# A change to a kernel

A Trainium2 kernel in Tile. Each change is traced through the code before it is run; then its result is given, and at the end why.

## The inputs

From the reference program:

~~~python
D_MODEL = 1024
BATCH = 1
SEQ = 256
DEPTH = 2
N_A_LAYERS = (DEPTH + 1) // 2
N_B_LAYERS = DEPTH - N_A_LAYERS
HEAD_DIM = 64
MEM_HEADS = 4
MEM_WIDTH = MEM_HEADS * HEAD_DIM
PRIMARY_WIDTH = D_MODEL - MEM_WIDTH
B_HEADS = PRIMARY_WIDTH // HEAD_DIM
CONV_CH = PRIMARY_WIDTH
CONV_WIDTH = 31
D_FF = 256 * ((8 * D_MODEL // 3 + 255) // 256)
MOBA_BLOCK = 256
MOBA_TOPK = 3
Q_CHUNK = 16
ROPE_THETA = 500000.0
ROPE_DIM = HEAD_DIM // 4
EPS = 1e-6
kernel_name = 'conformer_conv_moba_yoco_hybrid'
_drawn_inputs = setup_inputs
def setup_inputs(seed: int = 0) -> dict:
    key = jax.random.key(seed)
    it = iter(jax.random.split(key, 64))
    def w(shape, fan_in):
        return jax.random.normal(next(it), shape, jnp.float32) * fan_in ** -0.5
    def gain(shape):
        return 1.0 + 0.01 * jax.random.normal(next(it), shape, jnp.float32)
    def bias(shape):
        return 0.01 * jax.random.normal(next(it), shape, jnp.float32)
    x = jax.random.normal(next(it), (BATCH, SEQ, D_MODEL), jnp.float32)
    mem = jax.random.normal(next(it), (BATCH, 256, D_MODEL), jnp.float32)
    offsets = jax.random.randint(next(it), (BATCH, 1), 0, 8192, dtype=jnp.int32)
    positions = (offsets + jnp.arange(SEQ, dtype=jnp.int32)[None, :]).astype(jnp.int32)
    return {
        'x': x, 'mem': mem, 'positions': positions,
        'ffn1_norm_g': gain((DEPTH, D_MODEL)),
        'ffn1_w_gate': w((DEPTH, D_MODEL, D_FF), D_MODEL),
        'ffn1_w_up': w((DEPTH, D_MODEL, D_FF), D_MODEL),
        'ffn1_w_down': w((DEPTH, D_FF, D_MODEL), D_FF),
        'mix_norm_g': gain((DEPTH, D_MODEL)),
        'mem_norm_g': gain((DEPTH, D_MODEL)),
        'w_mem_kv': w((DEPTH, D_MODEL, 2 * MEM_WIDTH), D_MODEL),
        'mem_q_norm_g': gain((DEPTH, HEAD_DIM)),
        'mem_k_norm_g': gain((DEPTH, HEAD_DIM)),
        'w_o': w((DEPTH, PRIMARY_WIDTH + MEM_WIDTH, D_MODEL), PRIMARY_WIDTH + MEM_WIDTH),
        'ffn2_norm_g': gain((DEPTH, D_MODEL)),
        'ffn2_w_gate': w((DEPTH, D_MODEL, D_FF), D_MODEL),
        'ffn2_w_up': w((DEPTH, D_MODEL, D_FF), D_MODEL),
        'ffn2_w_down': w((DEPTH, D_FF, D_MODEL), D_FF),
        'a_w_in': w((N_A_LAYERS, D_MODEL, 2 * CONV_CH + MEM_WIDTH), D_MODEL),
        'a_dw_kernel': w((N_A_LAYERS, CONV_WIDTH, 1, CONV_CH), CONV_WIDTH),
        'a_dw_bias': bias((N_A_LAYERS, CONV_CH)),
        'a_ln_g': gain((N_A_LAYERS, CONV_CH)),
        'a_ln_b': bias((N_A_LAYERS, CONV_CH)),
        'kv_norm_g': gain((D_MODEL,)),
        'w_kv': w((D_MODEL, 2 * PRIMARY_WIDTH), D_MODEL),
        'k_norm_g': gain((HEAD_DIM,)),
        'b_w_in': w((N_B_LAYERS, D_MODEL, PRIMARY_WIDTH + MEM_WIDTH), D_MODEL),
        'b_q_norm_g': gain((N_B_LAYERS, HEAD_DIM)),
    }
def setup_inputs(seed=0):
    import zlib
    import numpy as np
    out = dict(_drawn_inputs(seed))
    spreads = {}
    factors = {'ffn1_norm_g': 8.0,
     'mix_norm_g': 8.0,
     'mem_norm_g': 8.0,
     'mem_q_norm_g': 8.0,
     'mem_k_norm_g': 8.0,
     'ffn2_norm_g': 8.0,
     'a_dw_bias': 35.936,
     'a_ln_g': 64.0,
     'a_ln_b': 64.0,
     'kv_norm_g': 34.272,
     'k_norm_g': 35.813,
     'b_q_norm_g': 38.359}
    for name, (base, spread) in spreads.items():
        noise = np.random.default_rng([zlib.crc32(name.encode()), seed]).standard_normal(out[name].shape)
        drawn = base * np.exp(spread * noise) if base else spread * noise
        out[name] = __import__('jax').numpy.asarray(drawn.astype(out[name].dtype))
    for name, factor in factors.items():
        out[name] = (out[name] * factor).astype(out[name].dtype)
    return out
~~~

## The kernel

This version passes the check below.

~~~python
from contextlib import ExitStack
import numpy as np
import concourse.bass as bass
import concourse.tile as tile
from concourse import mybir
from concourse._compat import with_exitstack
F32 = mybir.dt.float32
F32R = mybir.dt.float32r
BF16 = mybir.dt.bfloat16
I32 = mybir.dt.int32
AF = mybir.ActivationFunctionType
ALU = mybir.AluOpType
AX = mybir.AxisListType
P = 128
DM = 1024
KD = DM // P
SEQ = 256
NT = SEQ // P
DFF = 2816
KF = DFF // P
HD = 64
MEM_HEADS = 4
MW = MEM_HEADS * HD
PW = DM - MW
BH = PW // HD
NPAIR = BH // 2
CC = PW // P
TAPS = 31
PAD = TAPS - 1
ROT = 16
HALF = ROT // 2
EPS = 1e-6
SCALE = HD ** -0.5
CH = 2048
HC = 1024
NEG = -1e30
SPLIT_CHUNKS = 2
DVE_TAPS = (12, 31, 0, 31, 16, 4)
POOL_TAPS = (19, 0, 31, 0, 15, 0)
PE_TAPS = TAPS - DVE_TAPS[-1] - POOL_TAPS[-1]
MEM_AT = 7
LO_POOL = 4
Q_AT = 6
INV_FREQ = [float.fromhex(h) for h in (
    "0x1.0000000000000p+0", "0x1.8d27600000000p-3", "0x1.3411900000000p-5", "0x1.ddee9e0000000p-8",
    "0x1.72ba420000000p-10", "0x1.1f91f00000000p-12", "0x1.be21880000000p-15", "0x1.5a0f4e0000000p-17")]
TWO_PI = 6.283185307179586
PI_1 = 6.28125
PI_2 = 0.0019340515136718750
PI_3 = TWO_PI - PI_1 - PI_2
ROUND = 12582912.0
V_FFN1, V_MIX, V_MEM, V_FFN2, V_KV = 0, 16, 32, 48, 64
V_TAP = 72
V_CB = V_TAP + CC * TAPS
V_LG = V_CB + CC
V_LB = V_LG + CC
NV = V_LB + CC
TAP_PE = V_TAP + CC * TAPS - PE_TAPS
G_MQ, G_MK, G_K, G_Q = 0, 2, 4, 5
NG = 6
C_ID, C_MASK, C_FREQ = 0, P, 2 * P
NCONST = 2 * P + HALF
@with_exitstack
def tile_kernel(ctx: ExitStack, tc: tile.TileContext, w, xT, memT, pos, vec, hg, const, out):
    nc = tc.nc
    cp = ctx.enter_context(tc.tile_pool(name="cp", bufs=1))
    wp = ctx.enter_context(tc.tile_pool(name="wp", bufs=3))
    yp = ctx.enter_context(tc.tile_pool(name="yp", bufs=2))
    tp = ctx.enter_context(tc.tile_pool(name="tp", bufs=2))
    ps = ctx.enter_context(tc.tile_pool(name="ps", bufs=2, space=bass.MemoryType.PSUM))
    cst = cp.tile([P, NCONST], F32, name="cst")
    vt = cp.tile([P, NV], F32, name="vt")
    gt = cp.tile([P, NG * HD], F32, name="gt")
    pt = cp.tile([P, NT], I32, name="pt")
    x = cp.tile([P, KD, SEQ], F32, name="x")
    mT = cp.tile([P, KD, SEQ], F32, name="mT", tag="t8k")
    ident = cst[:, C_ID:C_ID + P]
    nc.scalar.dma_start(vt[:, :V_TAP], vec[:, :V_TAP])
    raw0 = wp.tile([P, CH], F32, name="raw0", tag="raw", bufs=3)
    nc.sync.dma_start(x[:, :2], xT[:, :2])
    nc.sync.dma_start(raw0[:, :HC // 2], w[0][:, :HC // 2])
    nc.sync.dma_start(x[:, 2:4], xT[:, 2:4])
    nc.sync.dma_start(raw0[:, HC // 2:HC], w[0][:, HC // 2:HC])
    nc.sync.dma_start(x[:, 4:6], xT[:, 4:6])
    nc.sync.dma_start(x[:, 6:], xT[:, 6:])
    nc.sync.dma_start(raw0[:, HC:], w[0][:, HC:])
    nc.scalar.dma_start(cst, const)
    onec = cp.tile([P, 1], F32, name="onec")
    nc.vector.memset(onec, 1.0 / DM)
    onel = cp.tile([P, 1], F32, name="onel")
    nc.vector.memset(onel, 1.0 / PW)
    onem = cp.tile([P, P], F32, name="onem")
    nc.vector.memset(onem, 1.0 / PW)
    mhalf = cp.tile([P, 16], F32, name="mhalf")
    nc.vector.memset(mhalf, -0.5)
    state = {"chunk": 0, "half": 0, "raw": None, "order": False, "last": None}
    def behind(i, other):
        tc.add_manual_dep(i.ins, other.ins.name,
                          mybir.DependencyInfo(mybir.DependencyClass.NoSync, mybir.DependencyReason.DATA),
                          reason="issue order")
    def in_order(i):
        if state["order"] and state["last"] is not None:
            behind(i, state["last"])
        state["last"] = i
    def mmul(*a, **k):
        i = nc.tensor.matmul(*a, **k)
        in_order(i)
        return i
    def transp(*a, **k):
        in_order(nc.tensor.transpose(*a, **k))
    def load_chunk(n):
        if n == 0:
            return raw0
        raw = wp.tile([P, CH], F32, name=f"raw{n}", tag="raw", bufs=3)
        if n < 3:
            nc.sync.dma_start(raw[:, :HC], w[n][:, :HC])
            state["sync"] = nc.sync.dma_start(raw[:, HC:], w[n][:, HC:])
        else:
            state["sync"] = nc.sync.dma_start(raw, w[n])
        return raw
    def raw_chunk():
        assert state["half"] == 0
        state["chunk"] += 1
        return load_chunk(state["chunk"] - 1)
    def half_chunk(lo_after=None):
        n, h = state["chunk"], state["half"]
        if h == 0:
            state["raw"] = load_chunk(n)
        raw = state["raw"][:, h * HC:(h + 1) * HC]
        wh = wp.tile([P, HC], F32R, name=f"wh{n}_{h}", tag="wh", bufs=4)
        wl = wp.tile([P, HC], F32R, name=f"wl{n}_{h}", tag="wl", bufs=4)
        q = HC // 2 if n == 0 and h == 0 else HC
        for c in range(0, HC, q):
            s = slice(c, c + q)
            state["act"] = nc.scalar.activation(wh[:, s], raw[:, s], AF.Copy)
            if lo_after is None:
                state["dve"] = nc.vector.tensor_tensor(wl[:, s], raw[:, s], wh[:, s].bitcast(F32), op=ALU.subtract)
        if lo_after is None:
            pass
        else:
            behind(nc.gpsimd.tensor_tensor(wl, raw, wh.bitcast(F32), op=ALU.subtract), lo_after)
        state["chunk"], state["half"] = (n, 1) if h == 0 else (n + 1, 0)
        return wh, wl
    def tiles_of(n_half, n_lo=0, lo_after=None):
        for n in range(n_half):
            wh, wl = half_chunk(lo_after if n < n_lo else None)
            for i in range(8):
                yield wh[:, i * P:(i + 1) * P], wl[:, i * P:(i + 1) * P]
    def mm3(o, wt, yh, yl, k, first, last):
        h, l = wt
        mmul(o, h, yh[:, k], start=first, stop=False)
        mmul(o, h, yl[:, k], start=False, stop=False)
        mmul(o, l, yh[:, k], start=False, stop=last)
    def mm_group(o, y):
        for k, wt in enumerate(tiles_of(1)):
            mm3(o[:, :SEQ], wt, y[0], y[1], k, k == 0, k == KD - 1)
    def mm3_tok(o, wh, wl, yh, yl, t, k, n, first, last):
        s = slice(t * P, (t + 1) * P)
        c = slice(k % 4 * n, (k % 4 + 1) * n)
        mmul(o, yh[:, k, s], wh[:, c], start=first, stop=False)
        mmul(o, yh[:, k, s], wl[:, c], start=False, stop=False)
        mmul(o, yl[:, k, s], wh[:, c], start=False, stop=last)
    def psum(name, tag="mm", bufs=4):
        return ps.tile([P, 512], F32, name=name, tag=tag, bufs=bufs)
    def y_tiles(name):
        return (yp.tile([P, KD, SEQ], F32R, name=name + "h", tag="yh"),
                yp.tile([P, KD, SEQ], F32R, name=name + "l", tag="yl"))
    def y_both(name):
        return y_tiles(name) + (yp.tile([P, KD, SEQ], F32, name=name + "w", tag="yl"),)
    def scaled_split(y, src, k, g):
        if len(y) == 3:
            yh, yl, yw = y
            nc.scalar.activation(yw[:, k], src, AF.Copy, scale=vt[:, g + k:g + k + 1])
            nc.scalar.activation(yh[:, k], yw[:, k], AF.Copy)
            nc.vector.tensor_tensor(yl[:, k], yw[:, k], yh[:, k].bitcast(F32), op=ALU.subtract)
            return
        yh, yl = y
        nc.scalar.activation(yh[:, k], src, AF.Copy, scale=vt[:, g + k:g + k + 1])
        nc.vector.scalar_tensor_tensor(yl[:, k], src, vt[:, g + k:g + k + 1], yh[:, k].bitcast(F32),
                                       op0=ALU.mult, op1=ALU.subtract)
    def square_sum(name, acc, src, first):
        if first:
            nc.scalar.activation(acc, src, AF.Square)
        else:
            sq = tp.tile([P, SEQ], F32, name=name, tag="sq")
            nc.scalar.activation(sq, src, AF.Square)
            nc.gpsimd.tensor_tensor(acc, acc, sq, op=ALU.add)
    def rstd_cols(name, acc):
        pr = psum(name + "p", "aux", 2)
        for i in range(NT):
            mmul(pr[:, i:i + 1], acc[:, i * P:(i + 1) * P], onec, start=True, stop=True)
        v = tp.tile([P, NT], F32, name=name + "v", tag="rv")
        nc.vector.tensor_scalar(v, pr[:, :NT], EPS, None, op0=ALU.add)
        r = tp.tile([P, NT], F32, name=name, tag="rc", bufs=3)
        nc.gpsimd.tensor_tensor(r, v, mhalf[:, :NT], op=ALU.pow)
        return r
    def bcast_rows(name, r):
        pb = psum(name + "p", "aux", 2)
        for i in range(NT):
            transp(pb[:, i * P:(i + 1) * P], r[:, i:i + 1].to_broadcast([P, P]), ident)
        rb = tp.tile([P, SEQ], F32, name=name, tag="rb")
        nc.vector.tensor_copy(rb, pb[:, :SEQ])
        return rb
    def norm_stats(name, acc):
        r = rstd_cols(name + "r", acc)
        return r, bcast_rows(name + "b", r)
    def new_acc(name):
        return tp.tile([P, SEQ], F32, name=name, tag="acc")
    def ffn(name, y, acc, nexts, store=False, both=False, hook=None):
        yh, yl = y
        hh = cp.tile([P, KF, SEQ], F32R, name=name + "hh", tag="hh")
        hl = cp.tile([P, KF, SEQ], F32R, name=name + "hl", tag="hl")
        rb = None
        for j in range(KF):
            if hook and j > 1:
                with tc.issue_after(state["act"].ins), tc.issue_after(state["dve"].ins), \
                        tc.issue_after(state["sync"].ins):
                    hook(j)
            pg, pu = psum(f"{name}g{j}"), psum(f"{name}u{j}")
            for o in (pg, pu):
                mm_group(o, y)
                if acc is None:
                    acc = new_acc(name + "acc0")
                    with tc.issue_after(state["act"].ins):
                        for k in range(KD):
                            square_sum(f"{name}q0{k}", acc, x[:, k], k == 0)
            if rb is None:
                _, rb = norm_stats(name + "n", acc)
            g = tp.tile([P, SEQ], F32, name=f"{name}gs{j}", tag="g")
            nc.vector.tensor_tensor(g, pg[:, :SEQ], rb, op=ALU.mult)
            s = tp.tile([P, SEQ], F32, name=f"{name}s{j}", tag="s")
            nc.scalar.activation(s, g, AF.Silu)
            h = tp.tile([P, SEQ], F32, name=f"{name}h{j}", tag="h")
            nc.vector.tensor_tensor(h, pu[:, :SEQ], s, op=ALU.mult)
            nc.scalar.activation(hh[:, j], h, AF.Copy)
            nc.vector.tensor_tensor(hl[:, j], h, hh[:, j].bitcast(F32), op=ALU.subtract)
        ys = [(y_both if both else y_tiles)(f"{name}y{i}") for i in range(len(nexts))]
        acc = new_acc(name + "acc")
        it = tiles_of(KD * KF // 8)
        for m in range(KD):
            po = psum(f"{name}o{m}")
            for k in range(KF):
                mm3(po[:, :SEQ], next(it), hh, hl, k, k == 0, k == KF - 1)
            d = tp.tile([P, SEQ], F32, name=f"{name}d{m}", tag="g")
            nc.vector.scalar_tensor_tensor(d, po[:, :SEQ], 0.5, rb, op0=ALU.mult, op1=ALU.mult)
            nc.vector.tensor_tensor(x[:, m], d, x[:, m], op=ALU.add)
            if store:
                nc.sync.dma_start(out[m], x[:, m])
                continue
            for yy, g in zip(ys, nexts):
                scaled_split(yy, x[:, m], m, g)
            square_sum(f"{name}q{m}", acc, x[:, m], m == 0)
        return ys, acc
    def heads_norm(name, t, n):
        sq = tp.tile([P, MW], F32, name=name + "q", tag="sq")
        nc.scalar.activation(sq[:, :n * HD], t, AF.Square)
        ms = tp.tile([P, 4], F32, name=name + "m", tag="ms")
        nc.vector.tensor_reduce(ms[:, :n], sq[:, :n * HD].rearrange("p (h d) -> p h d", d=HD), axis=AX.X, op=ALU.add)
        return ms
    def rope(name, q3, t):
        n = q3.shape[1]
        a = tp.tile([P, 4, ROT], F32, name=name + "a", tag="ra")
        b = tp.tile([P, 4, ROT], F32, name=name + "b", tag="rbb")
        nc.vector.tensor_tensor(a[:, :n], q3[:, :, :ROT], cosT[:, t, None, :].to_broadcast([P, n, ROT]), op=ALU.mult)
        nc.vector.tensor_tensor(b[:, :n, :HALF], q3[:, :, HALF:ROT],
                                sinT[:, t, None, :HALF].to_broadcast([P, n, HALF]), op=ALU.mult)
        nc.vector.tensor_tensor(b[:, :n, HALF:], q3[:, :, :HALF],
                                sinT[:, t, None, HALF:].to_broadcast([P, n, HALF]), op=ALU.mult)
        nc.vector.tensor_tensor(q3[:, :, :ROT], a[:, :n], b[:, :n], op=ALU.add)
    def gain_b(g, n):
        return gt[:, None, g * HD:(g + 1) * HD].to_broadcast([P, n, HD])
    def to_heads_T(name, src, dst, pair0, t):
        pp = psum(name, "aux", 2)
        for i in range(2):
            transp(pp[:, i * P:(i + 1) * P], src[:, i * P:(i + 1) * P], ident)
        nc.scalar.activation(dst[:, pair0:pair0 + 2, t * P:(t + 1) * P],
                             pp[:, :2 * P].rearrange("p (a b) -> p a b", a=2), AF.Copy)
    def proj_tok(name, y, use):
        os_ = [psum(f"{name}{t}") for t in range(NT)]
        if len(y) == 3:
            raw = raw_chunk()
            for k in range(KD):
                for t in range(NT):
                    mmul(os_[t][:, :MW], y[2][:, k, t * P:(t + 1) * P], raw[:, k * MW:(k + 1) * MW],
                                     start=k == 0, stop=k == KD - 1)
            for t in range(NT):
                use(t, os_[t][:, :MW])
            return
        yh, yl = y[:2]
        for k in range(KD):
            if k % 4 == 0:
                wh, wl = half_chunk()
            for t in range(NT):
                mm3_tok(os_[t][:, :MW], wh, wl, yh, yl, t, k, MW, k == 0, k == KD - 1)
        for t in range(NT):
            use(t, os_[t][:, :MW])
    def keys(name, y, r, g, dst, pair0, rot):
        def use(t, o):
            tt = tp.tile([P, MW], F32, name=f"{name}t{t}", tag="tok")
            nc.scalar.activation(tt, o, AF.Copy, scale=r[:, t:t + 1])
            ms = heads_norm(f"{name}s{t}", tt, 4)
            v = tp.tile([P, 4], F32, name=f"{name}v{t}", tag="hv")
            nc.vector.tensor_scalar(v, ms, 1.0 / HD, EPS, op0=ALU.mult, op1=ALU.add)
            rk = tp.tile([P, 4], F32, name=f"{name}r{t}", tag="hr")
            nc.gpsimd.tensor_tensor(rk, v, mhalf[:, :4], op=ALU.pow)
            t3 = tt.rearrange("p (h d) -> p h d", d=HD)
            nc.vector.tensor_tensor(t3, t3, rk[:, :, None].to_broadcast([P, 4, HD]), op=ALU.mult)
            nc.gpsimd.tensor_tensor(t3, t3, gain_b(g, 4), op=ALU.mult)
            if rot:
                rope(f"{name}o{t}", t3, t)
            to_heads_T(f"{name}p{t}", tt, dst, pair0, t)
        proj_tok(name + "k", y, use)
    def values(name, y, r, dst, col0):
        def use(t, o):
            nc.scalar.activation(dst[:, t, col0:col0 + MW], o, AF.Copy, scale=r[:, t:t + 1])
        proj_tok(name + "v", y, use)
    def queries(name, y, r, g, dst, pair0, cdst, head0, rot, defer=None):
        def use(t, o):
            ms = heads_norm(f"{name}s{t}", o, 4)
            qg = tp.tile([P, MW], F32, name=f"{name}t{t}", tag="tok")
            q3 = qg.rearrange("p (h d) -> p h d", d=HD)
            nc.vector.tensor_tensor(q3, o.rearrange("p (h d) -> p h d", d=HD), gain_b(g, 4), op=ALU.mult)
            r2 = tp.tile([P, 1], F32, name=f"{name}r2{t}", tag="r2")
            nc.vector.tensor_scalar(r2, r[:, t:t + 1], r[:, t:t + 1], 1.0 / HD, op0=ALU.mult, op1=ALU.mult)
            v = tp.tile([P, 4], F32, name=f"{name}v{t}", tag="hv")
            nc.vector.tensor_scalar(v, ms, r2, EPS, op0=ALU.mult, op1=ALU.add)
            rq = tp.tile([P, 4], F32, name=f"{name}r{t}", tag="hr")
            nc.gpsimd.tensor_tensor(rq, v, mhalf[:, :4], op=ALU.pow)
            nc.vector.tensor_scalar(cdst[:, head0:head0 + 4, t], rq, r[:, t:t + 1], SCALE, op0=ALU.mult, op1=ALU.mult)
            if rot:
                rope(f"{name}o{t}", q3, t)
            def turn():
                to_heads_T(f"{name}p{t}", qg, dst, pair0, t)
            if defer is None:
                turn()
            else:
                defer.append(turn)
        proj_tok(name + "q", y, use)
    def attend_pair(name, qT, cq, head0, kT, v, vcol0, pair, cat, kc, causal):
        po = {}
        def steps(e):
            hs = slice(e * HD, (e + 1) * HD)
            h = head0 + e
            S = psum(f"{name}s{e}", "sc", 2)
            if causal:
                spans = ((0, P), (P, 3 * P))
                width = 3 * P
            else:
                spans = ((0, SEQ), (SEQ, 2 * SEQ))
                width = 2 * SEQ
            for t, (lo, hi) in enumerate(spans):
                mmul(S[:, lo:hi], qT[hs, pair, t * P:(t + 1) * P], kT[hs, pair, :hi - lo],
                     start=True, stop=not causal)
                if causal:
                    mmul(S[:, hi - P:hi], identb, maskb, start=False, stop=True)
            mx = tp.tile([P, NT], F32, name=f"{name}m{e}", tag="mx")
            if causal:
                for t, (lo, hi) in enumerate(spans):
                    nc.vector.tensor_reduce(mx[:, t:t + 1], S[:, lo:hi], axis=AX.X, op=ALU.max)
            else:
                nc.vector.tensor_reduce(mx, S.rearrange("p (t k) -> p t k", t=NT), axis=AX.X, op=ALU.max)
            nb = tp.tile([P, NT], F32, name=f"{name}n{e}", tag="nb")
            nc.vector.scalar_tensor_tensor(nb, mx, -1.0, cq[:, h, :], op0=ALU.mult, op1=ALU.mult)
            pr = tp.tile([P, 512], F32, name=f"{name}p{e}", tag="pr")
            sm = tp.tile([P, NT], F32, name=f"{name}u{e}", tag="sm")
            for t, (lo, hi) in enumerate(spans):
                nc.scalar.activation(pr[:, lo:hi], S[:, lo:hi], AF.Exp, bias=nb[:, t:t + 1],
                                     scale=cq[:, h, t:t + 1], accum_out=sm[:, t:t + 1])
            rs = tp.tile([P, NT], F32, name=f"{name}rs{e}", tag="rs")
            nc.vector.reciprocal(rs, sm)
            for t, (lo, hi) in enumerate(spans):
                nc.vector.tensor_scalar(pr[:, lo:hi], pr[:, lo:hi], rs[:, t:t + 1], None, op0=ALU.mult)
            yield
            pp = psum(f"{name}pp{e}", "aux", 2)
            if causal:
                blocks = ((0, 0), (P, P), (2 * P, 2 * P))
            else:
                blocks = ((0, 0), (P, 2 * P), (2 * P, P), (3 * P, 3 * P))
            for src, dst in blocks:
                transp(pp[:, dst:dst + P], pr[:, src:src + P], ident)
            pT = tp.tile([P, 512], F32, name=f"{name}t{e}", tag="pT")
            nc.scalar.activation(pT[:, :width], pp[:, :width], AF.Copy)
            yield
            if e == 0:
                po[0] = psum(name + "o")
            o = po[0]
            vc = slice(vcol0 + e * HD, vcol0 + (e + 1) * HD)
            mmul(o[hs, :SEQ], v[:, 0, vc], pT[:, :SEQ], start=True, stop=False)
            if causal:
                mmul(o[hs, P:SEQ], v[:, 1, vc], pT[:, SEQ:SEQ + P], start=False, stop=True)
            else:
                mmul(o[hs, :SEQ], v[:, 1, vc], pT[:, SEQ:], start=False, stop=True)
            if e == 1:
                ch, cl = cat
                nc.scalar.activation(ch[:, kc], o[:, :SEQ], AF.Copy)
                nc.vector.tensor_tensor(cl[:, kc], o[:, :SEQ], ch[:, kc].bitcast(F32), op=ALU.subtract)
            yield
        return steps(0), steps(1)
    def run(pair):
        for st in pair:
            for _ in st:
                pass
    def mem_prep(layer):
        y = y_tiles(f"my{layer}")
        for k in range(KD):
            scaled_split(y, mT[:, k], k, V_MEM + layer * KD)
        return y
    def mem_kv(layer, y, rm):
        kT = cp.tile([P, 2, SEQ], F32, name=f"mk{layer}", tag="mk")
        v = cp.tile([P, NT, MW], F32, name=f"mv{layer}", tag="mv")
        keys(f"mk{layer}", y, rm, G_MK + layer, kT, 0, False)
        values(f"mv{layer}", y, rm, v, 0)
        return kT, v
    def out_proj(name, cat, g, *lo):
        pos = [psum(f"{name}o{i}") for i in range(KD // 2)]
        o = [pos[m // 2][:, m % 2 * SEQ:(m % 2 + 1) * SEQ] for m in range(KD)]
        it = tiles_of(KD, *lo)
        first = {}
        def mm(m, k, last):
            (h, l), (yh, yl) = next(it), cat
            i = mmul(o[m], h, yh[:, k], start=m % 2 == 0 and k == CC, stop=False, skip_group_check=True)
            if k == CC:
                first[m] = i
                if m % 2:
                    behind(i, first[m - 1])
            mmul(o[m], h, yl[:, k], start=False, stop=False, skip_group_check=True)
            mmul(o[m], l, yh[:, k], start=False, stop=last, skip_group_check=True)
        for m in range(KD):
            for k in range(CC, KD):
                mm(m, k, False)
        yield
        ys = y_tiles(name + "y")
        acc = new_acc(name + "acc")
        for m in range(KD):
            for k in range(CC):
                mm(m, k, k == CC - 1)
            nc.vector.tensor_tensor(x[:, m], o[m], x[:, m], op=ALU.add)
            scaled_split(ys, x[:, m], m, g)
            square_sum(f"{name}q{m}", acc, x[:, m], m == 0)
        yield ys, acc
    y = y_tiles("y0")
    for k in range(KD):
        scaled_split(y, x[:, k], k, V_FFN1)
    kv0 = []
    def prepare(j):
        if j == MEM_AT:
            my = mem_prep(0)
            kv0.extend(mem_kv(0, my, rm))
        if j >= 10:
            for i in range((j - 10) * 4, min((j - 9) * 4, PE_TAPS)):
                nc.scalar.activation(diag[:, i], ident, AF.Copy, scale=vt[:, TAP_PE + i:TAP_PE + i + 1])
        if j != 3:
            return
        nc.sync.dma_start(vt[:, V_TAP:], vec[:, V_TAP:])
        nc.sync.dma_start(pt, pos)
        nc.sync.dma_start(gt, hg)
        nc.sync.dma_start(mT, memT)
        nc.vector.tensor_copy(identb, ident)
        nc.vector.tensor_copy(maskb, cst[:, C_MASK:C_MASK + P])
        posf = cp.tile([P, NT], F32, name="posf")
        nc.vector.tensor_copy(posf, pt)
        ang = cp.tile([P, NT, HALF], F32, name="ang")
        for i in range(NT):
            nc.vector.tensor_scalar(ang[:, i], cst[:, C_FREQ:C_FREQ + HALF], posf[:, i:i + 1], None, op0=ALU.mult)
        for shift, dst in ((0.25, cosT), (0.0, sinT)):
            kk = tp.tile([P, NT, HALF], F32, name="kk", tag="kk")
            nc.vector.tensor_scalar(kk, ang, 1.0 / TWO_PI, shift, op0=ALU.mult, op1=ALU.add)
            nc.vector.tensor_scalar(kk, kk, ROUND, ROUND, op0=ALU.add, op1=ALU.subtract)
            rr = tp.tile([P, NT, HALF], F32, name="rr", tag="rr")
            nc.vector.scalar_tensor_tensor(rr, kk, -PI_1, ang, op0=ALU.mult, op1=ALU.add)
            nc.vector.scalar_tensor_tensor(rr, kk, -PI_2, rr, op0=ALU.mult, op1=ALU.add)
            nc.vector.scalar_tensor_tensor(rr, kk, -PI_3, rr, op0=ALU.mult, op1=ALU.add)
            if shift:
                nc.vector.tensor_scalar(rr, rr, TWO_PI / 4, None, op0=ALU.add)
            nc.vector.tensor_scalar(rr, rr, 3.1415925, -3.1415925, op0=ALU.min, op1=ALU.max)
            nc.scalar.activation(dst[:, :, HALF:], rr, AF.Sin)
            if shift:
                nc.vector.tensor_copy(dst[:, :, :HALF], dst[:, :, HALF:])
            else:
                nc.vector.tensor_scalar(dst[:, :, :HALF], dst[:, :, HALF:], -1.0, None, op0=ALU.mult)
        macc = tp.tile([P, SEQ], F32, name="macc", tag="macc", bufs=1)
        for k in range(KD):
            square_sum(f"mq{k}", macc, mT[:, k], k == 0)
        nc.vector.tensor_copy(rm, rstd_cols("rm_", macc))
    identb = cp.tile([P, P], BF16, name="identb")
    maskb = cp.tile([P, P], BF16, name="maskb")
    cosT = cp.tile([P, NT, ROT], F32, name="cosT")
    sinT = cp.tile([P, NT, ROT], F32, name="sinT")
    rm = cp.tile([P, NT], F32, name="rm")
    diag = cp.tile([P, PE_TAPS, P], F32, name="diag", tag="kv")
    (y,), acc = ffn("a", y, None, (V_MIX,), both=True, hook=prepare)
    hp = cp.tile([P, CC, PAD + SEQ], F32, name="hp", tag="hh")
    cv = cp.tile([P, CC, SEQ], F32, name="cv", tag="hl")
    nc.gpsimd.memset(hp[:, :, :PAD], 0.0)
    acc_p = [psum("cvp0", "aux", 2), psum("cvp1", "sc", 2)]
    last = psum("cvp2")
    tap = [[vt[:, V_TAP + c * TAPS + i:V_TAP + c * TAPS + i + 1] for i in range(TAPS)] for c in range(CC)]
    bias = [vt[:, V_CB + c:V_CB + c + 1] for c in range(CC)]
    rr = {}
    def whole_group(o, raw, i, ks):
        for k in ks:
            mmul(o[:, :SEQ], raw[:, (i * KD + k) * P:(i * KD + k + 1) * P], y[2][:, k], start=k == 0, stop=k == KD - 1)
    def glu_in(c):
        pa, pg = psum(f"ca{c}"), psum(f"cg{c}")
        if c == 0:
            mm_group(pa, y)
            state["order"] = True
            r = rstd_cols("cnr", acc)
            it = enumerate(tiles_of(1))
            for k, wt in it:
                mm3(pg[:, :SEQ], wt, y[0], y[1], k, k == 0, k == KD - 1)
                if k == 4:
                    rr["b"] = bcast_rows("cnb", r)
            rr["r"] = r
        elif c < SPLIT_CHUNKS:
            mm_group(pa, y)
            mm_group(pg, y)
        else:
            raw = raw_chunk()
            whole_group(pa, raw, 0, range(KD))
            whole_group(pg, raw, 1, range(KD))
        with tc.high_priority():
            g = tp.tile([P, SEQ], F32, name=f"cgs{c}", tag="g")
            nc.vector.tensor_tensor(g, pg[:, :SEQ], rr["b"], op=ALU.mult)
            s = tp.tile([P, SEQ], F32, name=f"cs{c}", tag="s")
            nc.scalar.activation(s, g, AF.Sigmoid)
            a = tp.tile([P, SEQ], F32, name=f"cas{c}", tag="h")
            nc.vector.tensor_tensor(a, pa[:, :SEQ], rr["b"], op=ALU.mult)
            nc.vector.tensor_tensor(hp[:, c, PAD:], a, s, op=ALU.mult)
    def win(c, i):
        return hp[:, c, i:i + SEQ]
    def conv(c):
        nd, np_ = DVE_TAPS[c], POOL_TAPS[c]
        bi = bias[c]
        if np_:
            nc.scalar.activation(cv[:, c], win(c, nd), AF.Identity, scale=tap[c][nd], bias=bias[c])
            for i in range(nd + 1, nd + np_):
                q = tp.tile([P, SEQ], F32, name=f"cq{c}_{i}", tag="cvq")
                nc.scalar.activation(q, win(c, i), AF.Copy, scale=tap[c][i])
                state["pool"] = nc.gpsimd.tensor_tensor(cv[:, c], cv[:, c], q, op=ALU.add)
            bi = None
        if nd:
            o = last[:, :SEQ] if c == CC - 1 else acc_p[c == 1][:, (c == 3) * SEQ:((c == 3) + 1) * SEQ]
            for i in range(nd):
                end = i == nd - 1 and bi is not None and c < CC - 1
                if i == 0 and c < CC - 1:
                    nc.vector.tensor_scalar(o, win(c, 0), tap[c][0], bi, op0=ALU.mult,
                                            op1=ALU.bypass if bi is None else ALU.add)
                else:
                    nc.vector.scalar_tensor_tensor(cv[:, c] if end else o, win(c, i), tap[c][i], o,
                                                   op0=ALU.mult, op1=ALU.add)
            if c == CC - 1:
                nc.scalar.activation(cv[:, c], o, AF.Identity, bias=bias[c])
            elif bi is None:
                nc.vector.tensor_tensor(cv[:, c], o, cv[:, c], op=ALU.add)
    qT = cp.tile([P, 2, SEQ], F32, name="q0T", tag="q0T")
    cq = cp.tile([P, MEM_HEADS, NT], F32, name="cq0", tag="cq")
    kT, v = kv0
    for c in range(CC):
        glu_in(c)
        if c < CC - 1:
            conv(c)
    taps5 = iter(range(PE_TAPS))
    def last_conv(n):
        for _, i in zip(range(n), taps5):
            mmul(last[:, :SEQ], diag[:, i], win(CC - 1, DVE_TAPS[-1] + i), start=i == 0, stop=i == PE_TAPS - 1)
    turns = []
    queries("mq0", y, rr["r"], G_MQ, qT, 0, cq, 0, False, turns)
    cat = y_tiles("cat0")
    heads = [st for pr_ in range(2)
             for st in attend_pair(f"am0{pr_}", qT, cq, 2 * pr_, kT, v, pr_ * P, pr_, cat, CC + pr_, False)]
    last_conv(12)
    for turn in turns:
        turn()
    last_conv(TAPS)
    with tc.high_priority():
        conv(CC - 1)
    next(heads[0])
    next(heads[1])
    pm = psum("lnm", "aux", 2)
    for c in range(CC):
        mmul(pm[:, :SEQ], onem, cv[:, c], start=c == 0, stop=c == CC - 1)
    with tc.high_priority():
        mean = tp.tile([P, SEQ], F32, name="mean", tag="mean", bufs=1)
        nc.vector.tensor_copy(mean, pm[:, :SEQ])
        sqs = []
        for c in range(CC):
            nc.vector.tensor_tensor(cv[:, c], cv[:, c], mean, op=ALU.subtract)
            sq = tp.tile([P, SEQ], F32, name=f"lq{c}", tag="lq", bufs=3)
            nc.scalar.activation(sq, cv[:, c], AF.Square)
            sqs.append(sq)
    next(heads[0])
    next(heads[2])
    next(heads[0])
    next(heads[1])
    next(heads[3])
    next(heads[1])
    with tc.high_priority():
        pv = psum("lnv", "aux", 2)
        for c in range(CC):
            for i in range(NT):
                mmul(pv[:, i:i + 1], sqs[c][:, i * P:(i + 1) * P], onel, start=c == 0 and i == 0,
                     stop=c == CC - 1, skip_group_check=True)
        vc = tp.tile([P, NT], F32, name="lnvc", tag="rv")
        nc.vector.tensor_scalar(vc, pv[:, :NT], EPS, None, op0=ALU.add)
        rl = tp.tile([P, NT], F32, name="lnr", tag="rc", bufs=3)
        nc.gpsimd.tensor_tensor(rl, vc, mhalf[:, :NT], op=ALU.pow)
    next(heads[2])
    next(heads[2])
    rlb = bcast_rows("lnb", rl)
    for c in range(CC):
        z = tp.tile([P, SEQ], F32, name=f"lz{c}", tag="g")
        nc.vector.tensor_tensor(z, cv[:, c], rlb, op=ALU.mult)
        p_ = tp.tile([P, SEQ], F32, name=f"lp{c}", tag="s")
        nc.scalar.activation(p_, z, AF.Silu, scale=vt[:, V_LG + c:V_LG + c + 1], bias=vt[:, V_LB + c:V_LB + c + 1])
        nc.scalar.activation(cat[0][:, c], p_, AF.Copy)
        nc.vector.tensor_tensor(cat[1][:, c], p_, cat[0][:, c].bitcast(F32), op=ALU.subtract)
    next(heads[3])
    next(heads[3])
    oproj = out_proj("oa", cat, V_FFN2, LO_POOL, state["pool"])
    next(oproj)
    state["order"] = False
    y, acc = next(oproj)
    (ykv, y), acc = ffn("b", y, acc, (V_KV, V_FFN1 + KD))
    rkv = rstd_cols("rkv", acc)
    kvs = cp.tile([P, 2 * NPAIR * SEQ], F32, name="kvs", tag="kv")
    kTs = kvs[:, :NPAIR * SEQ].rearrange("p (a s) -> p a s", a=NPAIR)
    vs = kvs[:, NPAIR * SEQ:].rearrange("p (t c) -> p t c", t=NT)
    for i in range(3):
        keys(f"sk{i}", ykv, rkv, G_K, kTs, 2 * i, True)
    for i in range(3):
        values(f"sv{i}", ykv, rkv, vs, i * MW)
    kv1 = []
    def prepare1(j):
        if j == MEM_AT:
            my = mem_prep(1)
            kv1.extend(mem_kv(1, my, rm))
    (y,), acc = ffn("c", y, acc, (V_MIX + KD,), hook=prepare1)
    r = rstd_cols("rq", acc)
    qT = cp.tile([P, KD, SEQ], F32, name="q1T", tag="t8k")
    cq = cp.tile([P, BH + MEM_HEADS, NT], F32, name="cq1", tag="cq1")
    queries("mq1", y, r, G_MQ + 1, qT, NPAIR, cq, BH, False)
    for i in range(3):
        queries(f"bq{i}", y, r, G_Q, qT, 2 * i, cq, 4 * i, True)
    kT, v = kv1
    cat = y_tiles("cat1")
    mq = qT[:, NPAIR:]
    for pr_ in range(2):
        run(attend_pair(f"am1{pr_}", mq, cq, BH + 2 * pr_, kT, v, pr_ * P, pr_, cat, CC + pr_, False))
    for pr_ in range(NPAIR):
        run(attend_pair(f"ab{pr_}", qT, cq, 2 * pr_, kTs, vs, pr_ * P, pr_, cat, pr_, True))
    oproj = out_proj("ob", cat, V_FFN2 + KD)
    next(oproj)
    y, acc = next(oproj)
    ffn("d", y, acc, (), store=True)
    assert state["chunk"] * CH * P == w.shape[0] * CH * P, state
def _pack_weights(np_, d):
    parts = []
    def a_tiles(m, ks, ncol):
        return m.reshape(ks, P, ncol, P).transpose(1, 2, 0, 3)
    def chunks(t):
        t = t.reshape(P, -1, CH)
        parts.append(t.transpose(1, 0, 2))
    def pair(m0, m1, n):
        a, b = a_tiles(m0, KD, n), a_tiles(m1, KD, n)
        chunks(np_.stack([a, b], axis=2))
    def cols(m):
        n = m.shape[1] // MW
        chunks(m.reshape(KD, P, n, MW).transpose(1, 2, 0, 3))
    def out_w(m):
        t = a_tiles(m, KD, KD)
        chunks(t[:, :, CC:])
        chunks(t[:, :, :CC])
    def ffn_kv(which, layer, memory):
        pair(d[f"{which}_w_gate"][layer], d[f"{which}_w_up"][layer], KF)
        if memory:
            up = parts.pop()
            cols(d["w_mem_kv"][layer])
            kv = parts.pop()
            parts.append(np_.concatenate([up[:MEM_AT], kv, up[MEM_AT:]], axis=0))
        chunks(a_tiles(d[f"{which}_w_down"][layer], KF, KD))
    ffn_kv("ffn1", 0, True)
    w_in = d["a_w_in"][0]
    pair(w_in[:, :PW], w_in[:, PW:2 * PW], CC)
    up = parts.pop()
    cols(w_in[:, 2 * PW:])
    q = parts.pop()
    parts.append(np_.concatenate([up[:Q_AT], q, up[Q_AT:]], axis=0))
    out_w(d["w_o"][0])
    ffn_kv("ffn2", 0, False)
    cols(d["w_kv"])
    ffn_kv("ffn1", 1, True)
    b_in = d["b_w_in"][0]
    cols(np_.concatenate([b_in[:, PW:], b_in[:, :PW]], axis=1))
    out_w(d["w_o"][1])
    ffn_kv("ffn2", 1, False)
    return np_.ascontiguousarray(np_.concatenate(parts, axis=0))
def _pack_vectors(np_, d):
    def c(v):
        return v.reshape(-1, P).T
    parts = []
    for n in ("ffn1_norm_g", "mix_norm_g", "mem_norm_g", "ffn2_norm_g"):
        parts += [c(d[n][0]), c(d[n][1])]
    parts.append(c(d["kv_norm_g"]))
    taps = d["a_dw_kernel"][0, :, 0, :]
    parts.append(taps.reshape(TAPS, CC, P).transpose(2, 1, 0).reshape(P, CC * TAPS))
    parts += [c(d["a_dw_bias"][0]), c(d["a_ln_g"][0]), c(d["a_ln_b"][0])]
    return np_.ascontiguousarray(np_.concatenate(parts, axis=1))
def _constants(np_):
    c = np_.zeros((P, NCONST), np_.float32)
    c[:, C_ID:C_ID + P] = np_.eye(P, dtype=np_.float32)
    q, k = np_.arange(P)[:, None], np_.arange(P)[None, :]
    c[:, C_MASK:C_MASK + P] = np_.where(k <= q, 0.0, NEG)
    c[:, C_FREQ:] = np_.asarray(INV_FREQ, np_.float32)[None, :]
    return c
def kernel(**inputs):
    import concourse.bacc as bacc
    from concourse.bass_utils import run_bass_kernel_spmd
    d = {k: np.asarray(v) for k, v in inputs.items()}
    def tr(a):
        return np.ascontiguousarray(a[0].T.reshape(KD, P, SEQ).transpose(1, 0, 2))
    hg = np.concatenate([d["mem_q_norm_g"][0], d["mem_q_norm_g"][1], d["mem_k_norm_g"][0], d["mem_k_norm_g"][1],
                         d["k_norm_g"], d["b_q_norm_g"][0]])
    arrays = {
        "w": _pack_weights(np, d),
        "xT": tr(d["x"]),
        "memT": tr(d["mem"]),
        "pos": np.ascontiguousarray(d["positions"].reshape(NT, P).T),
        "vec": _pack_vectors(np, d),
        "hg": np.ascontiguousarray(np.broadcast_to(hg[None, :], (P, NG * HD))),
        "const": _constants(np),
    }
    nc = bacc.Bacc("TRN2", target_bir_lowering=False, num_devices=1)
    args = [nc.dram_tensor(f"in_{n}", a.shape, mybir.dt.from_np(a.dtype), kind="ExternalInput").ap()
            for n, a in arrays.items()]
    out = nc.dram_tensor("out", (KD, P, SEQ), F32, kind="ExternalOutput").ap()
    with tile.TileContext(nc, schedule_with_timeline_sim=True) as tc:
        tile_kernel(tc, *args, out)
    r = run_bass_kernel_spmd(nc, [{f"in_{n}": a for n, a in arrays.items()}], core_ids=[0])
    got = r.results[0]["out"]
    return np.ascontiguousarray(got.reshape(DM, SEQ).T)[None]
~~~

## The check

Each version is built for the chip and then run in the instruction-level simulator with its race detector on. The run must end, and the outputs must be finite and agree with the reference within bounds. A version can fail by a data race, a semaphore race, a deadlock, NaN or inf, wrong values, a read of memory that it has not written, or a refusal by the build. The simulator fills memory that was never written with NaN and refuses most reads of bytes that still belong to an earlier tile. Tile gives a tile its slot at its first write; tiles of one tag take their slots in the order in which the code first writes them, while other ready work may be reordered; a deadlock over slots is found when the kernel is built.

## Change 1, to the kernel above

~~~diff
--- before.py
+++ after.py
@@ -38,7 +38,7 @@
 DVE_TAPS = (12, 31, 0, 31, 16, 4)
 POOL_TAPS = (19, 0, 31, 0, 15, 0)
 PE_TAPS = TAPS - DVE_TAPS[-1] - POOL_TAPS[-1]
-MEM_AT = 7
+MEM_AT = 9
 LO_POOL = 4
 Q_AT = 6
 INV_FREQ = [float.fromhex(h) for h in (
@@ -75,6 +75,10 @@
     x = cp.tile([P, KD, SEQ], F32, name="x")
     mT = cp.tile([P, KD, SEQ], F32, name="mT", tag="t8k")
     ident = cst[:, C_ID:C_ID + P]
+    onec = cp.tile([P, 1], F32, name="onec")
+    nc.vector.memset(onec, 1.0 / DM)
+    warm = cp.tile([P, 1], F32, name="warm")
+    nc.scalar.activation(warm, onec, AF.Silu)
     nc.scalar.dma_start(vt[:, :V_TAP], vec[:, :V_TAP])
     raw0 = wp.tile([P, CH], F32, name="raw0", tag="raw", bufs=3)
     nc.sync.dma_start(x[:, :2], xT[:, :2])
@@ -84,9 +88,6 @@
     nc.sync.dma_start(x[:, 4:6], xT[:, 4:6])
     nc.sync.dma_start(x[:, 6:], xT[:, 6:])
     nc.sync.dma_start(raw0[:, HC:], w[0][:, HC:])
-    nc.scalar.dma_start(cst, const)
-    onec = cp.tile([P, 1], F32, name="onec")
-    nc.vector.memset(onec, 1.0 / DM)
     onel = cp.tile([P, 1], F32, name="onel")
     nc.vector.memset(onel, 1.0 / PW)
     onem = cp.tile([P, P], F32, name="onem")
@@ -115,6 +116,8 @@
         if n < 3:
             nc.sync.dma_start(raw[:, :HC], w[n][:, :HC])
             state["sync"] = nc.sync.dma_start(raw[:, HC:], w[n][:, HC:])
+            if n == 1:
+                nc.sync.dma_start(cst, const)
         else:
             state["sync"] = nc.sync.dma_start(raw, w[n])
         return raw
@@ -167,7 +170,7 @@
                 yp.tile([P, KD, SEQ], F32R, name=name + "l", tag="yl"))
     def y_both(name):
         return y_tiles(name) + (yp.tile([P, KD, SEQ], F32, name=name + "w", tag="yl"),)
-    def scaled_split(y, src, k, g):
+    def scaled_split(y, src, k, g, on_dve=False):
         if len(y) == 3:
             yh, yl, yw = y
             nc.scalar.activation(yw[:, k], src, AF.Copy, scale=vt[:, g + k:g + k + 1])
@@ -175,7 +178,10 @@
             nc.vector.tensor_tensor(yl[:, k], yw[:, k], yh[:, k].bitcast(F32), op=ALU.subtract)
             return
         yh, yl = y
-        nc.scalar.activation(yh[:, k], src, AF.Copy, scale=vt[:, g + k:g + k + 1])
+        if on_dve:
+            nc.vector.tensor_scalar(yh[:, k], src, vt[:, g + k:g + k + 1], None, op0=ALU.mult)
+        else:
+            nc.scalar.activation(yh[:, k], src, AF.Copy, scale=vt[:, g + k:g + k + 1])
         nc.vector.scalar_tensor_tensor(yl[:, k], src, vt[:, g + k:g + k + 1], yh[:, k].bitcast(F32),
                                        op0=ALU.mult, op1=ALU.subtract)
     def square_sum(name, acc, src, first):
@@ -440,7 +446,7 @@
         yield ys, acc
     y = y_tiles("y0")
     for k in range(KD):
-        scaled_split(y, x[:, k], k, V_FFN1)
+        scaled_split(y, x[:, k], k, V_FFN1, k % 2 == 1)
     kv0 = []
     def prepare(j):
         if j == MEM_AT:
@@ -449,7 +455,7 @@
         if j >= 10:
             for i in range((j - 10) * 4, min((j - 9) * 4, PE_TAPS)):
                 nc.scalar.activation(diag[:, i], ident, AF.Copy, scale=vt[:, TAP_PE + i:TAP_PE + i + 1])
-        if j != 3:
+        if j != 5:
             return
         nc.sync.dma_start(vt[:, V_TAP:], vec[:, V_TAP:])
         nc.sync.dma_start(pt, pos)
~~~

### Trace

1. The hunks, in the diff's order:
   - `MEM_AT` goes from 7 to 9. It is read by `prepare`, `prepare1` and `ffn_kv` in the packing.
   - `onec` and its memset move ahead of the first DMAs. A new `warm` [P, 1] F32 tile in `cp` takes a ScalarE Silu of `onec`.
   - `nc.scalar.dma_start(cst, const)` leaves the prologue, and the old `onec` lines leave with it.
   - `load_chunk` gains `if n == 1: nc.sync.dma_start(cst, const)`.
   - `scaled_split` gains `on_dve`, with a VectorE `tensor_scalar` that writes `yh[:, k]`.
   - The y0 loop passes `k % 2 == 1`.
   - `prepare` does its one-time work at j = 5, no longer at j = 3.

2. `MEM_AT` and the chunk count. Each j of `ffn` takes `mm_group` twice, and each `mm_group` takes one half chunk, so one chunk per j. The hook runs before them, so at j = 9 `state["chunk"]` is 9. `mem_kv` then takes two chunks: `keys` takes two halves (k = 0 and k = 4), and `values` takes two more. `w_mem_kv` has 512 columns, and `cols` makes 512/256 = 2 chunks, placed by `up[:MEM_AT], kv, up[MEM_AT:]` after rows 0..8. Host and kernel agree, for layer 1 as well. KF = 22, so 9 is in range, and `hook and j > 1` holds. `state["half"]` is 0 there. The total number of chunks does not change, so the final assert still holds.

3. `prepare` at j = 5. It writes `vt[:, V_TAP:]`, `pt`, `gt`, `mT`, `identb`, `maskb`, `cosT`, `sinT` and `rm`. Which reads come earlier than j = 5? `mem_prep(0)` reads `mT`, and `mem_kv` reads `rm` and `gt`, all at j = 9. `diag` reads `TAP_PE` columns from j = 10, with 4 per j and 27 in all, so j = 10..16. The conv columns, `cosT` and `maskb` are read after `ffn("a")`. The y0 scales and the V_MIX scales lie below V_TAP = 72, which the first ScalarE DMA fills. Every reader stays behind its writer in the code.

4. `warm`. `nc.vector.memset(onec, 1.0 / DM)` is written before `nc.scalar.activation(warm, onec, AF.Silu)`, and Tile generates the cross-engine wait. `warm` is never read. Its column is tiny, in a pool with bufs=1. SBUF to SBUF on ScalarE is legal, and Silu is already used in `ffn`. `onec` is next read in `rstd_cols`, and its value stays 1/1024.

5. `on_dve`. Odd k now run `nc.vector.tensor_scalar(yh[:, k], src, vt[...], None, op0=ALU.mult)`. `src` is `x[:, k]`, F32 [P, 256] in SBUF; the scalar is [P, 1] F32 in SBUF; the output is F32R. The next VectorE instruction already writes `yl` as F32R with the same pointer scalar. It reads `yh[:, k]` on the same engine. The Trainium skill's VectorE page says the DRAIN does not make such a read safe without a semaphore, but Tile tracks that RAW and emits the wait. `yl` subtracts whatever was actually stored in `yh`, so the high and low parts still sum to the product. All operands start at partition 0. Nothing fails here.

6. `cst`. Who writes it now? Only the line in `load_chunk` under `if n == 1`. When is `load_chunk(1)` called? `half_chunk` calls it only at `if h == 0: state["raw"] = load_chunk(n)`, so with chunk = 1 and half = 0.

7. The first trip of `ffn("a")`, j = 0, by hand:
   - The hook is skipped, since j > 1 is false.
   - `mm_group(pg0, y)`: `tiles_of(1)` takes one `half_chunk` with (n, h) = (0, 0). `load_chunk(0)` returns `raw0` at once, before any DMA line. State becomes (0, 1).
   - `acc is None`, so `acc0` is built from `x[:, k]`.
   - `mm_group(pu0, y)`: `half_chunk` with (0, 1). No load happens because h is 1. State becomes (1, 0).
   - `if rb is None: _, rb = norm_stats(name + "n", acc)` follows, still at j = 0.

   Could the generator pull one half further? `for n in range(n_half)` with n_half = 1 ends after eight tiles, so nothing is prefetched.

8. Inside `norm_stats`: `rstd_cols` uses `onec` and `mhalf`, both written. `bcast_rows` then issues `transp(pb[:, i * P:(i + 1) * P], r[:, i:i + 1].to_broadcast([P, P]), ident)` for i = 0 and 1. `ident` is `cst[:, C_ID:C_ID + P]`. Up to this line no instruction has written `cst`. The only DMA into it is traced at j = 1, when `mm_group(pg1, y)` calls `load_chunk(1)`.

9. Might the scheduler run that DMA first and save the read? Dependencies are recorded in the order in which instructions are traced. The transposes come first as readers and the DMA later as a writer, so any edge between them is WAR and holds the DMA behind the transposes. No RAW edge makes the transposes wait for `const`. A tile also takes its slot at its first write, so at this read `cst` has no written bytes of its own.

10. If the read did execute, it would pick up NaN fill as the identity. `pb`, then `rb`, and then every gate and up product would be built without a valid identity. The NaN is a consequence; the illegal read comes before it. The later readers of `cst`, at j = 5 (`identb`, `maskb`, the frequency columns) and j ≥ 9, come after the DMA and are sound.

11. Weighing. The packing, the delayed `prepare`, `warm` and the VectorE split all close. The moved `cst` load does not: its first reader is at the end of j = 0 and its writer is at the start of j = 1, a fault certain on every schedule. The printed lines do not show whether the builder or the simulator reports it, but the nature is a read of a tile never written. Since the refusal of such a read is met before a NaN reaches a value, the forecast is G, with E or a build refusal as lesser possibilities.

Verdict before the run: it reads memory that it has not written, or goes out of bounds (chance of passing: 3 in 100).

### Result

The version read memory that it had not written, or went out of bounds.

~~~text
RuntimeError: Attempt to read data for sbuf tensor cst_70 (id: 6) accessed memory that's uninitialized
~~~

## Trying a fix

Steps 7 and 8 of the trace found this fault: the message's `cst_70` is the tile `cst`, read as `ident` by the transposes of `bcast_rows` at j = 0, before `load_chunk(1)` issues its only DMA. The repair must issue that DMA earlier, still on the sync queue and behind the prologue loads; `load_chunk(0)` does both.

~~~diff
--- before.py
+++ after.py
@@ -112,4 +112,5 @@
     def load_chunk(n):
         if n == 0:
+            nc.sync.dma_start(cst, const)
             return raw0
         raw = wp.tile([P, CH], F32, name=f"raw{n}", tag="raw", bufs=3)
@@ -117,6 +118,4 @@
             nc.sync.dma_start(raw[:, :HC], w[n][:, :HC])
             state["sync"] = nc.sync.dma_start(raw[:, HC:], w[n][:, HC:])
-            if n == 1:
-                nc.sync.dma_start(cst, const)
         else:
             state["sync"] = nc.sync.dma_start(raw, w[n])
~~~

`load_chunk(0)` runs exactly once, at the first `half_chunk` of `ffn("a")`, so `cst` is written before the first transpose and Tile makes that transpose wait. No tile, slot or chunk count changes, and `state["sync"]` is still set at n = 1, before the first hook. What remains is a fault that the first one hid, in `warm`, the VectorE split or the later `prepare`; the trace found all three sound, so a pass is likely. Chance of passing: 93 in 100.

The patched version passed the check.

The run confirms that `cst` is loaded before its first reader and that no second fault was hidden; the patched version was not run on a chip. This cures the fault. It gives up the place after chunk 1's loads, since the constants are now issued ahead of them. The end of the prologue's sync loads should serve too (not run). The sync queue is the change's choice and not a need of the repair: the kernel above issues the load on the ScalarE queue and passes. No run tested the other hunks alone.

## Why change 1 failed

The deciding rule is that a read needs an earlier write in program order: a load traced after its reader gives only write-after-read and makes no reader wait. The code and the message bear this out. Before the change, `nc.scalar.dma_start(cst, const)` in the prologue preceded every use of `ident`. A chip would be harmed (not run): the code gives it no identity there, so `rb` would be built from leftover SBUF bytes.

The trace in hindsight. The forecast was right, and steps 7 and 8 decided it. Step 9 closed the escape through reordering. The result bears out step 11's choice of an unwritten read over NaN: the check stops on uninitialized memory before any NaN reaches an output. The patched version keeps the other hunks, so its pass supports the closings of steps 2 to 5 in the simulator.

To carry over. When a load is moved into a lazily called helper guarded by an index, find the loop trip that first calls it with that index and check that this comes, in program order, before the first read of the tile, aliases such as `ident` included.
